# A change to a kernel

A Trainium2 kernel in raw Bass. Each change is traced through the code before it is run; then its result is given, and at the end why.

## The inputs

From the reference program:

~~~python
D_MODEL = 1024
BATCH = 1
SEQ = 1024
DEPTH = 1
RET_HEADS = 4
RET_HEAD_DIM = 128
RET_WIDTH = RET_HEADS * RET_HEAD_DIM
RET_CHUNK = 128
SWA_Q_HEADS = 8
SWA_KV_HEADS = 2
SWA_HEAD_DIM = 64
SWA_WIDTH = SWA_Q_HEADS * SWA_HEAD_DIM
SWA_KV_WIDTH = SWA_KV_HEADS * SWA_HEAD_DIM
WINDOW = 128
MIX_WIDTH = RET_WIDTH + SWA_WIDTH
IN_COLS = 4 * RET_WIDTH + SWA_WIDTH + 2 * SWA_KV_WIDTH
ROPE_THETA = 10000.0
PEER_HEADS = 8
PEER_N_KEYS = 128
PEER_N_EXPERTS = PEER_N_KEYS * PEER_N_KEYS
PEER_QUERY_DIM = 256
PEER_HALF = PEER_QUERY_DIM // 2
PEER_TOPK = 16
PEER_TOKEN_BLOCK = 128
LN_EPS = 1e-5
GN_EPS = 1e-6
ALPHA = (2.0 * DEPTH) ** 0.25
BETA = (8.0 * DEPTH) ** -0.25
NEG_INF = -1e30
kernel_name = "hymba_retnet_swa_peer_deepnorm"
_drawn_inputs = setup_inputs
def setup_inputs(seed: int = 0) -> dict:
    key = jax.random.key(seed)
    ks = jax.random.split(key, 13)
    f32 = jnp.float32
    col_scale = jnp.concatenate([
        jnp.ones((2 * RET_WIDTH,), f32),
        jnp.full((RET_WIDTH,), BETA, f32),
        jnp.ones((RET_WIDTH,), f32),
        jnp.ones((SWA_WIDTH + SWA_KV_WIDTH,), f32),
        jnp.full((SWA_KV_WIDTH,), BETA, f32),
    ])
    x = jax.random.normal(ks[0], (BATCH, SEQ, D_MODEL), f32)
    w_in = jax.random.normal(ks[1], (DEPTH, D_MODEL, IN_COLS), f32) * (D_MODEL ** -0.5) * col_scale
    ret_gn_w = 1.0 + 0.02 * jax.random.normal(ks[2], (DEPTH, RET_WIDTH), f32)
    swa_sinks = 0.5 * jax.random.normal(ks[3], (DEPTH, SWA_Q_HEADS), f32)
    w_out = jax.random.normal(ks[4], (DEPTH, MIX_WIDTH, D_MODEL), f32) * (MIX_WIDTH ** -0.5) * BETA
    ln1_w = 1.0 + 0.02 * jax.random.normal(ks[5], (DEPTH, D_MODEL), f32)
    ln1_b = 0.02 * jax.random.normal(ks[6], (DEPTH, D_MODEL), f32)
    w_pq = jax.random.normal(ks[7], (DEPTH, D_MODEL, PEER_HEADS * PEER_QUERY_DIM), f32) * (D_MODEL ** -0.5)
    peer_sub_keys = jax.random.normal(ks[8], (DEPTH, PEER_HEADS, 2, PEER_N_KEYS, PEER_HALF), f32) * (PEER_HALF ** -0.5)
    peer_u = jax.random.normal(ks[9], (DEPTH, PEER_N_EXPERTS, D_MODEL), f32) * (D_MODEL ** -0.5) * BETA
    peer_v = jax.random.normal(ks[10], (DEPTH, PEER_N_EXPERTS, D_MODEL), f32) * BETA
    ln2_w = 1.0 + 0.02 * jax.random.normal(ks[11], (DEPTH, D_MODEL), f32)
    ln2_b = 0.02 * jax.random.normal(ks[12], (DEPTH, D_MODEL), f32)
    return {"x": x, "w_in": w_in, "ret_gn_w": ret_gn_w, "swa_sinks": swa_sinks, "w_out": w_out,
            "ln1_w": ln1_w, "ln1_b": ln1_b, "w_pq": w_pq, "peer_sub_keys": peer_sub_keys,
            "peer_u": peer_u, "peer_v": peer_v, "ln2_w": ln2_w, "ln2_b": ln2_b}
def setup_inputs(seed=0):
    import zlib
    import numpy as np
    out = dict(_drawn_inputs(seed))
    spreads = {}
    factors = {'ret_gn_w': 5.7, 'swa_sinks': 8.0, 'ln2_w': 2.829, 'ln2_b': 2.887}
    for name, (base, spread) in spreads.items():
        noise = np.random.default_rng([zlib.crc32(name.encode()), seed]).standard_normal(out[name].shape)
        drawn = base * np.exp(spread * noise) if base else spread * noise
        out[name] = __import__('jax').numpy.asarray(drawn.astype(out[name].dtype))
    for name, factor in factors.items():
        out[name] = (out[name] * factor).astype(out[name].dtype)
    return out
~~~

## The kernel

This version passes the check below. Parts that the changes do not touch are left out, as marked.

~~~python
from contextlib import ExitStack
import numpy as np
import concourse.bass as bass
from concourse import mybir
F32 = mybir.dt.float32
F32R = mybir.dt.float32r
U32 = mybir.dt.uint32
ACT = mybir.ActivationFunctionType
ALU = mybir.AluOpType
AX = mybir.AxisListType
P = 128
D = 1024
T = 1024
KT = D // P
TB = T // P
RH, RD = 4, 128
RW = RH * RD
QH, KVH, SD = 8, 2, 64
G = QH // KVH
SW, SKV = QH * SD, KVH * SD
COLS = 4 * RW + SW + 2 * SKV
ALPHA = 2.0 ** 0.25
LN_EPS, GN_EPS = 1e-5, 1e-6
PH, NK, TOPK = 8, 128, 16
# ... lines 25 to 30 left out
GB = 2
DB = TB - GB
DT = DB * P
UB = 2
# ... lines 35 to 44 left out
def turns(eng, n, turn, last=1):
# ... lines 46 to 50 left out
class Chain:
    def __init__(self, eng, sem):
        self.eng, self.sem, self.n = eng, sem, 0
# ... lines 54 to 61 left out
def memory(nc, ctx):
    def sb(name, shape, dt=F32):
        return ctx.enter_context(nc.sbuf_tensor(name, shape, dt))
    def bank(name):
        return ctx.enter_context(nc.psum_tensor(name, [P, 512], F32))
# ... lines 67 to 80 stand in the diff
        w_hi = sb("w_hi", [P, 2, KT, 512], F32R)
        w_lo = sb("w_lo", [P, 2, KT, 512], F32R)
        rope = sb("rope", [P, TB, 2, RD // 2])
        rope64 = sb("rope64", [P, TB, 2, SD // 2])
        t_cos = sb("t_cos", [P, 512])
        t_sin = sb("t_sin", [P, 512])
        res = sb("res", [P, OUT, 512])
        ps = [bank(f"pp{i}") for i in range(NB)]
        x_here = [sem(f"x_here{k}") for k in range(KT)]
        w_here = [sem(f"w_here{k}") for k in range(KT)]
        rope_here = sem("rope_here")
        x_his, x_los = sem("x_his"), sem("x_los")
        w_his, w_los = sem("w_his"), sem("w_los")
        tile_done = sem("tile_done")
        res_act, res_dve = sem("res_act"), sem("res_dve")
        stored = [sem(f"stored{i}") for i in range(OUT)]
        own = sem("own_dve1")
        spent = [*x_here, *w_here, rope_here, x_his, x_los, w_his, w_los, tile_done, res_act, res_dve, *stored, own]
        tiles = [(c, tb) for c in range(len(chunks)) for tb in range(TB)]
        by_act = [chunks[c][0] in ("copy", "silu") for c, _ in tiles]
        def finished(n):
            return (res_act, sum(by_act[:n + 1])) if by_act[n] else (res_dve, n + 1 - sum(by_act[:n + 1]))
# ... lines 103 to 113 stand in the diff
                        for k in range(KT):
                            sp.wait_ge(w_los, c * KT + k + 1)
                            sp.dma_start(w_raw[:, k, 0:w], d["w_in"][:, k, c0:c0 + w]).then_inc(w_here[k], 16)
                    _, c0, w = chunks[c]
# ... lines 118 to 144 stand in the diff
                    w = chunks[c][2]
                    act.wait_ge(w_here[k], 16 * (c + 1))
# ... lines 147 to 156 stand in the diff
                    if by_act[n]:
                        act.wait_ge(tile_done, n + 1)
                        if n >= OUT:
                            act.wait_ge(stored[n % OUT], 16 * (n // OUT))
                        f = ACT.Silu if chunks[c][0] == "silu" else ACT.Copy
                        nc.scalar.activation(res[:, n % OUT, :], ps[n % NB][:], f).then_inc(res_act, 1)
            @block.gpsimd
            def _(pool):
                for c, (_, _, w) in enumerate(chunks):
                    for k in range(KT):
                        pool.wait_ge(w_his, c * KT + k + 1)
                        nc.gpsimd.tensor_tensor(w_lo[:, c % 2, k, 0:w], w_raw[:, k, 0:w],
                                                w_hi[:, c % 2, k, 0:w].bitcast(F32), ALU.subtract).then_inc(w_los, 1)
            @block.vector
            def _(v):
                chain = Chain(v, own)
                def rotate(src, out, cos, sin, heads, half):
                    n = heads * 2 * half
# ... lines 175 to 177 left out
                    o4 = out.rearrange("p (h a f) -> p h a f", h=heads, a=2)
                    cosb = bc(bc(cos, 1, 2), 1, heads)
                    sinb = bc(bc(sin, 1, 2), 1, heads)
                    nc.vector.tensor_tensor(c4, s4, cosb, ALU.mult)
# ... lines 182 to 191 stand in the diff
                        continue
                    kind = chunks[c][0]
                    v.wait_ge(tile_done, n + 1)
                    if n >= OUT:
                        v.wait_ge(stored[n % OUT], 16 * (n // OUT))
                    if finished(n)[1] > 1:
                        v.wait_ge(res_dve, finished(n)[1] - 1)
                    o = res[:, n % OUT]
                    if kind == "rot":
                        last = rotate(ps[n % NB][:], o, rope[:, tb, 0], rope[:, tb, 1], RH, RD // 2)
                    elif kind == "rot64":
                        last = rotate(ps[n % NB][:], o, rope64[:, tb, 0], rope64[:, tb, 1], QH, SD // 2)
                    else:
                        nc.vector.tensor_copy(o[:, SKV:2 * SKV], ps[n % NB][:, SKV:2 * SKV])
                        last = rotate(ps[n % NB][:, 0:SKV], o[:, 0:SKV], rope64[:, tb, 0], rope64[:, tb, 1],
                                      KVH, SD // 2)
                    last.then_inc(res_dve, 1)
    return spent
class Ahead:
    def __init__(self, nc, ctx):
        sb, _, sem = memory(nc, ctx)
        self.room = sb("room", [P, 2 * GROUP * T + 2 * D])
        self.taken = 0
        self.z_in = self.carve(GROUP, ZT)
        self.g_in = self.carve(DT // GT, GROUP * GT)
        self.LOADED = self.taken
        self.v_raw = [self.carve(D) for _ in range(2)]
        self.rows = [self.carve(D)]
# ... lines 220 to 225 stand in the diff
        self.taken = 0
        self.z_here, self.g_here = sem("ahead_z_here"), sem("ahead_g_here")
        self.v_here = [sem(f"v_here{e}") for e in range(2)]
        self.gelu_in, self.prod_in = sem("gelu_in"), sem("prod_in")
    def carve(self, *shape):
        n = int(np.prod(shape))
        piece = self.room[:, self.taken:self.taken + n]
        self.taken += n
        names = "abc"[:len(shape)]
        return piece.rearrange(f"p ({' '.join(names)}) -> p {' '.join(names)}", **dict(zip(names, shape)))
# ... lines 236 to 251 stand in the diff
        v_prev = room.carve(SKV)
        kz = sb("kz", [P, RH, P])
        retT = sb("retT", [P, RH, P])
        state = sb("state", [P, RH, P])
        stats, mv = room.carve(RH, 6), room.carve(RH, 2)
        gn_var, gn_rstd = sb("gn_var", [P, RH]), sb("gn_rstd", [P, RH])
        sm = room.carve(QH, 2 * P)
        mx, neg, sd = (room.carve(QH) for _ in range(3))
        sums, sink_e, den, rden = (room.carve(QH) for _ in range(4))
        pT = room.carve(QH, 2, P)
        ycat = room.carve(D)
        yT_hi, yT_lo = sb("yT_hi", [P, KT, P], F32R), sb("yT_lo", [P, KT, P], F32R)
        hr = room.carve(D)
        wo_raw = [wo_stage, hr, ln_w, ln_b]
        lstats, lmv = room.carve(2, 6), sb("lmv", [P, 2])
        l_var, l_rstd = sb("l_var", [P, 1]), sb("l_rstd", [P, 1])
        b = [bank(f"pa{i}") for i in range(8)]
# ... lines 269 to 277 stand in the diff
        kz_in, rqx_in, gate_in = sem("kz_in"), sem("rqx_in"), sem("gate_in")
        ret_s, swa_s, ret_sT = sem("ret_s"), sem("swa_s"), sem("ret_sT")
        ret_y, ret_kv = sem("ret_y"), sem("ret_kv")
# ... lines 281 to 288 left out
        kept = sem("kept")
        own, own_pool = sem("own_dve2"), sem("own_pool2")
        def parts(i):
            return not (isinstance(i, int) and i == TB), not (isinstance(i, int) and i == 0)
        with nc.Block() as block:
            @block.sync
            def _(sp):
                proj = d["proj"].rearrange("(n p) c -> n p c", p=P)
                x = d["x"].rearrange("(n p) c -> n p c", p=P)
                def load_qk(i):
                    for c in (slice(0, 2 * RW), slice(4 * RW, COLS - SKV)):
                        sp.dma_start(pj[:, c], proj[i][:, c]).then_inc(qk_here, 16)
                def load_v(i):
                    for c in (slice(2 * RW, 4 * RW), slice(COLS - SKV, COLS)):
                        sp.dma_start(pj[:, c], proj[i][:, c]).then_inc(v_here, 16)
                def load_wo(k):
                    sp.dma_start(wo_raw[k % 4][:], d["w_out"][:, k]).then_inc(wo_here[k % 4], 16)
                def turn(i):
                    front, back = parts(i)
                    more = front and not (isinstance(i, int) and i == TB - 1)
                    if more:
                        sp.wait_ge(ret_s, i + 1)
                        sp.wait_ge(kz_in, i + 1)
                        load_qk(i + 1)
                    if not back:
# ... lines 314 to 317 left out
                        sp.dma_start(ln_w[:], d["ln1_w"]).then_inc(norm_here, 16)
                        sp.dma_start(ln_b[:], d["ln1_b"]).then_inc(norm_here, 16)
                    if not front:
                        sp.wait_ge(kept, TB)
                        for p in range(2):
                            sp.dma_start(room.wq_raw[p], d["w_pq"][p]).then_inc(room.wq_here[p], 16)
                    if back:
                        sp.wait_ge(hTs, 2 * i)
                        sp.dma_start(d["h"][i - 1], hr[:]).then_inc(h_out, 16)
                    if front:
                        if back:
                            sp.wait_ge(h_out, 16 * i)
                        sp.dma_start(hr[:], x[i]).then_inc(x_here, 16)
# ... lines 331 to 341 stand in the diff
                turns(sp, TB + 1, turn, last=2)
                sp.wait_ge(h_out, 16 * TB)
            @block.tensor
            def _(pe):
                def project_out(i, a):
                    c = slice(a * 512, (a + 1) * 512)
# ... lines 348 to 353 left out
                def turn(i):
                    front, back = parts(i)
                    if front:
                        pe.wait_ge(qk_here, 32 * i + 32)
                        for out, c0 in ((RQ, 0), (RK, RW), (SQ, 4 * RW)):
                            for h in range(RH):
                                last = nc.tensor.transpose(out[:, h * P:(h + 1) * P],
                                                           pj[:, c0 + h * P:c0 + (h + 1) * P], ident[:])
                            last.then_inc(qkT, 1)
                        nc.tensor.transpose(SK[:, 0:P], pj[:, 4 * RW + SW:4 * RW + SW + SKV], ident[:]).then_inc(qkT, 1)
# ... lines 364 to 387 left out
                    if front:
                        pe.wait_ge(ret_sT, i + 1)
                        pe.wait_ge(rqx_in, i + 1)
                        pe.wait_ge(v_here, 32 * i + 32)
# ... lines 392 to 434 left out
                pe.wait_ge(ident_here, 16)
# ... lines 436 to 438 left out
            def _(act):
                def split_wo(ks):
                    for k in ks:
                        act.wait_ge(wo_here[k % 4], 16 * (k // 4 + 1))
                        nc.scalar.activation(wo_hi[:, k], wo_raw[k % 4][:], ACT.Copy).then_inc(wo_his, 1)
                def turn(i):
                    front, back = parts(i)
                    if front:
                        act.wait_ge(qkT, 4 * i + 1)
                        nc.scalar.activation(rqT[:].rearrange("p h t -> p (h t)"), RQ[:], ACT.Copy).then_inc(q_evac_a, 1)
                        act.wait_ge(qkT, 4 * i + 3)
                        nc.scalar.activation(sqT[:].rearrange("p h t -> p (h t)"), SQ[:], ACT.Copy).then_inc(q_evac_a, 1)
# ... lines 451 to 457 left out
                        for n in range(4):
                            act.wait_ge(pTs, 4 * i + n + 1)
                            nc.scalar.activation(pT[:, n * 2:n * 2 + 2].rearrange("p h a q -> p (h a q)"), b[n][:],
                                                 ACT.Copy).then_inc(pT_in, 1)
                        if not back:
                            split_wo(range(4, KT))
                    if back:
                        for n in range(2):
                            act.wait_ge(hTs, 2 * i - 1 + n)
                            nc.scalar.activation(hT_hi[:, 4 * n:4 * n + 4, bass.ds((i - 1) * P, P)],
                                                 HT[n][:].rearrange("p (k t) -> p k t", k=4), ACT.Copy).then_inc(hT_his, 1)
                    if front:
                        for n in range(2):
                            act.wait_ge(yTs, 2 * i + n + 1)
                            nc.scalar.activation(yT_hi[:, 4 * n:4 * n + 4].rearrange("p k t -> p (k t)"), YT[n][:],
                                                 ACT.Copy).then_inc(yT_his, 1)
                turns(act, TB + 1, turn)
            @block.gpsimd
            def _(pool):
                def split_wo(ks):
                    for k in ks:
                        pool.wait_ge(wo_his, k + 1)
                        nc.gpsimd.tensor_tensor(wo_lo[:, k], wo_raw[k % 4][:], wo_hi[:, k].bitcast(F32),
                                                ALU.subtract).then_inc(wo_los, 1)
                def turn(i):
                    front, back = parts(i)
                    if front:
                        pool.wait_ge(qk_here, 32 * i + 32)
# ... lines 486 to 490 left out
                        if not back:
                            pool.wait_ge(norm_here, 16)
                        pool.wait_ge(v_here, 32 * i + 32)
# ... lines 494 to 500 left out
                    if front:
                        pool.wait_ge(var_here, i + 1)
                        nc.gpsimd.tensor_tensor(gn_rstd[:], gn_var[:], minus_half[:], ALU.pow).then_inc(rstd_here, 1)
                        if not back:
                            split_wo(range(4, KT))
                            pool.wait_ge(norm_here, 48)
# ... lines 507 to 510 left out
                pool.wait_ge(const_here, 16 * 5)
                turns(pool, TB + 1, turn)
            @block.vector
            def _(v):
                chain = Chain(v, own)
                link = chain.link
                def turn(i):
                    front, back = parts(i)
                    if front:
                        wait(v, kept, i)
# ... lines 521 to 537 left out
                    if back:
                        v.wait_ge(x_here, 16 * i)
# ... lines 540 to 566 left out
                    if front:
# ... lines 568 to 584 left out
                        nc.vector.tensor_copy(skT[:, 0], skT[:, 1]).then_inc(kept, 1)
                    if back:
                        for n in range(2):
                            v.wait_ge(hT_his, 2 * i - 1 + n)
                            c = bass.ds((i - 1) * P, P)
                            nc.vector.tensor_tensor(hT_lo[:, 4 * n:4 * n + 4, c], HT[n][:].rearrange("p (k t) -> p k t", k=4),
                                                    hT_hi[:, 4 * n:4 * n + 4, c].bitcast(F32),
                                                    ALU.subtract).then_inc(hT_los, 1)
                    if front:
                        for n in range(2):
                            v.wait_ge(yT_his, 2 * i + n + 1)
                            nc.vector.tensor_tensor(yT_lo[:, 4 * n:4 * n + 4].rearrange("p k t -> p (k t)"), YT[n][:],
                                                    yT_hi[:, 4 * n:4 * n + 4].rearrange("p k t -> p (k t)").bitcast(F32),
                                                    ALU.subtract).then_inc(yT_los, 1)
                    if not back:
                        v.wait_ge(norm_here, 48)
# ... lines 601 to 605 left out
                v.wait_ge(const_here, 16 * 5)
                turns(v, TB + 1, turn)
class TopK:
    def __init__(self, nc, ctx, room):
        sb = memory(nc, ctx)[0]
        self.nc = nc
        self.places = sb("places", [P, TOPK])
        room.taken = room.AFTER_WQ
        self.s_cp = room.carve(2, 2, NK)
        self.s_left = room.carve(2, NK)
        self.cand, self.cand_left = room.carve(TOPK, TOPK), room.carve(TOPK * TOPK)
        self.pick = room.carve(2, 2 * TOPK, TOPK)
        assert room.taken <= room.LOADED
        self.top = sb("top", [P, 2, TOPK])
        self.ab = sb("ab", [P, 2, 2, TOPK], U32)
        self.top_i = sb("top_i", [P, 2, 2, PH, TOPK], U32)
        self.best, self.pos = sb("best", [P, 2, PH, TOPK]), sb("pos", [P, 2, PH, TOPK], U32)
        self.gap, self.gap_e = sb("gap", [P, 2, PH, TOPK]), sb("gap_e", [P, 2, PH, TOPK])
        self.gap_sum, self.gap_r = sb("gap_sum", [P, PH]), sb("gap_r", [P, PH])
        self.found = sb("found", [P, 2, 3, PH, TOPK])
# ... lines 626 to 634 left out
    def pairs(self, link, b, h):
        nc = self.nc
        link(nc.vector.tensor_tensor(self.cand[:], bc(self.top[:, 0], 2, TOPK), bc(self.top[:, 1], 1, TOPK), ALU.add))
        self.top16(link, self.cand[:].rearrange("p a b -> p (a b)"), self.cand_left[:],
                   self.best[:, b % 2, h], self.pos[:, b % 2, h])
    def gaps(self, b):
        best = self.best[:, b % 2]
        return self.nc.vector.tensor_tensor(self.gap[:, b % 2], best, bc(best[:, :, 0], 2, TOPK), ALU.subtract)
    def names(self, link, b, two):
        nc = self.nc
        hs = slice(2 * two, 2 * two + 2)
# ... lines 646 to 648 left out
        link(nc.vector.tensor_tensor(self.pick[:], bc(self.ab[:].rearrange("p a h k -> p a (h k)"), 3, TOPK),
                                     bc(bc(self.places[:], 1, 2 * TOPK), 1, 2), ALU.is_equal))
        for a in range(2):
            pick = self.pick[:, a].rearrange("p (h k) c -> p h k c", k=TOPK)
            last = nc.vector.tensor_tensor(pick, pick, bc(self.top_i[:, b % 2, a, hs], 2, TOPK), ALU.mult)
# ... lines 654 to 657 left out
        return self.nc.scalar.activation(self.gap_e[:, b % 2], self.gap[:, b % 2], ACT.Exp)
    def gates(self, link, b):
        nc = self.nc
        link(nc.vector.tensor_reduce(self.gap_sum[:], self.gap_e[:, b % 2], AX.X, ALU.add))
# ... lines 662 to 670 stand in the diff
        self.const_here = sem("const4")
        self.u_here = [sem(f"u_here{e}") for e in range(2)]
        self.u_hi_in = [sem(f"u_hi_in{e}") for e in range(2)]
        self.u_lo_in = [sem(f"u_lo_in{e}") for e in range(2)]
        self.nc = nc
    def hi(self, e):
        self.nc.scalar.activation(self.u_hi[e][:], self.u_raw[e][:], ACT.Copy).then_inc(self.u_hi_in[e], 1)
    def lo(self, e):
        self.nc.gpsimd.tensor_tensor(self.u_lo[e][:], self.u_raw[e][:], self.u_hi[e][:].bitcast(F32),
                                     ALU.subtract).then_inc(self.u_lo_in[e], 1)
def score(nc, d, hT_hi, hT_lo, tk, tiles, ahead):
    HT = T // 2
    with ExitStack() as ctx:
        sb, bank, sem = memory(nc, ctx)
        keysT = sb("keysT", [P, PAIRS, NK])
        w_raw = ahead.wq_raw
        w_hi = [sb(f"wq_hi{p}", [P, KT, P], F32R) for p in range(2)]
        w_lo = [sb(f"wq_lo{p}", [P, KT, P], F32R) for p in range(2)]
        qT = [sb(f"qT{p}", [P, T]) for p in range(2)]
# ... lines 690 to 693 left out
        w_here = ahead.wq_here
        w_his, w_los = sem("wq_his"), sem("wq_los")
# ... lines 696 to 698 left out
        own = sem("own_dve3")
        with nc.Block() as block:
            @block.sync
            def _(sp):
                def load(h):
                    for p in range(2):
                        wait(sp, w_los, 2 * h - 1 + p)
                        sp.dma_start(w_raw[p], d["w_pq"][2 * h + p]).then_inc(w_here[p], 16)
                sp.dma_start(keysT[:], d["keysT"]).then_inc(keys_here, 16)
# ... lines 708 to 714 stand in the diff
            @block.tensor
            def _(pe):
                def query(h, p, a):
                    if a == 0:
                        pe.wait_ge(w_los, 2 * h + p + 1)
                    c = slice(a * HT, (a + 1) * HT)
                    for k in range(KT):
                        nc.tensor.matmul(q_ps[p][a][:], w_hi[p][:, k], hT_hi[:, k, c], start=(k == 0), stop=False)
                        nc.tensor.matmul(q_ps[p][a][:], w_hi[p][:, k], hT_lo[:, k, c], start=False, stop=False)
                        last = nc.tensor.matmul(q_ps[p][a][:], w_lo[p][:, k], hT_hi[:, k, c],
                                                start=False, stop=(k == KT - 1))
                    last.then_inc(q_done, 1)
                def scores(h, p):
                    for a in range(2):
                        pe.wait_ge(q_act, 4 * h + 2 * p + a + 1)
                        wait(pe, s_act, 4 * h)
                        for n in range(4):
                            tb = 4 * a + n
                            last = nc.tensor.matmul(s_ps[p][a][:, n * P:(n + 1) * P], qT[p][:, tb * P:(tb + 1) * P],
# ... lines 734 to 747 left out
            def _(act):
                def split_w(h, p):
                    act.wait_ge(w_here[p], 16 * h + 16)
                    wait(act, q_done, 4 * h - 2 + 2 * p)
                    nc.scalar.activation(w_hi[p][:], w_raw[p], ACT.Copy).then_inc(w_his, 1)
                def query(h, p, a):
                    act.wait_ge(q_done, 4 * h + 2 * p + a + 1)
                    nc.scalar.activation(qT[p][:, a * HT:(a + 1) * HT], q_ps[p][a][:], ACT.Copy).then_inc(q_act, 1)
                def scores(h, p, a):
# ... lines 757 to 759 left out
                    nc.scalar.activation(s_out[:, 4 * a:4 * a + 4, p], s_ps[p][a][:].rearrange("p (t k) -> p t k", k=NK),
                                         ACT.Copy).then_inc(s_act, 1)
                def turn(h):
# ... lines 763 to 773 left out
                    else:
                        act.wait_ge(tiles.u_here[0], 16)
# ... lines 776 to 784 left out
                act.wait_ge(s_stored, 16 * PH)
            @block.gpsimd
            def _(pool):
                pool.wait_ge(tiles.u_hi_in[0], 1)
                tiles.lo(0)
            @block.vector
            def _(v):
                chain = Chain(v, own)
                link = chain.link
                def split_w(h, p):
                    v.wait_ge(w_his, 2 * h + p + 1)
                    nc.vector.tensor_tensor(w_lo[p][:], w_raw[p], w_hi[p][:].bitcast(F32),
                                            ALU.subtract).then_inc(w_los, 1)
# ... lines 798 to 817 left out
                for p in range(2):
                    split_w(0, p)
                v.wait_ge(places_here, 16)
                for h in range(PH):
                    turn(h)
def experts_in(nc, d, hT_hi, hT_lo, tk, tiles, ahead):
    CUT = ZT - 2 * P
    Q = PH // 2
# ... lines 826 to 829 left out
    GATE_BLOCKS = list(range(UB, TB)) + list(range(GB, UB))
    DOT_BLOCKS = [0] + list(range(GB, UB)) + list(range(1, GB))
    FIRST = TB - DB
    PRODUCTS_AT = [28, 28, 29, 29, 30, 31][:ZB]
    with ExitStack() as ctx:
        sb, bank, sem = memory(nc, ctx)
        ident, iota = tiles.ident, tiles.iota
        u_raw, u_hi, u_lo = tiles.u_raw, tiles.u_hi, tiles.u_lo
        z_sb = [sb(f"z_sb{e}", [P, ZT]) for e in range(2)]
        s_in = [sb(f"s_in{j}", [P, 2, NK]) for j in range(2)]
        iT, gT = sb("iT", [P, 2, P]), sb("gT", [P, P])
        hot = [sb(f"hot{g}", [P, 2, 4, NK]) for g in range(2)]
        hot1_g = [sb(f"hot1_g{g}", [P, 4, NK]) for g in range(2)]
# ... lines 843 to 849 stand in the diff
        g_ps = [ctx.enter_context(nc.psum_tensor(f"g_ps{g}", [P, 4, NK], F32)) for g in range(2)]
        near = ctx.enter_context(nc.psum_tensor("near", [P, 512], F32))
        iota_ps = near[:, 0:NK]
        const_here, u_here, u_hi_in, u_lo_in = tiles.const_here, tiles.u_here, tiles.u_hi_in, tiles.u_lo_in
# ... lines 854 to 869 left out
        own = sem("own_dve4")
# ... lines 871 to 885 left out
        with nc.Block() as block:
            @block.sync
            def _(sp):
# ... lines 889 to 892 left out
                for m in range(Q * TB):
                    for j in range(2):
                        if m < Q * (TB - 2):
                            wait(sp, s_taken[j], m)
                            sp.dma_start(s_in[j][:], scores[2 * m + j + 2 * PH].rearrange(
# ... lines 898 to 902 left out
                    if moved < UB and own_rows(m // Q, m % Q * 8).start > PH * TOPK * (moved - 1):
# ... lines 904 to 917 left out
                    elif n == 2:
                        for e in range(2):
                            sp.dma_start(ahead.v_raw[e][:], d["v"][e]).then_inc(ahead.v_here[e], 16)
                    elif n == 3:
                        for b in range(2):
                            sp.wait_ge(g_stored[b], 16 * Q * DB // 2)
                        sp.dma_start(ahead.g_in[:, last_chunks], gates[:, last_chunks, 0:GROUP * GT]
# ... lines 925 to 931 stand in the diff
                        pe.wait_ge(u_lo_in[e], i + 1)
                        wait(pe, z_read[e], 2 * i)
                    else:
                        wait(pe, z_read[1 - e], 2 * ((tile + 1) // 2))
                    cols = slice(UB * P, UB * P + CUT) if a == 0 else slice(UB * P + CUT, T)
                    o = z_ps[e][a]
                    for k in range(KT):
                        nc.tensor.matmul(o, u_hi[e][:, k], hT_hi[:, k, cols], start=(k == 0), stop=False)
                        nc.tensor.matmul(o, u_hi[e][:, k], hT_lo[:, k, cols], start=False, stop=False)
                        last = nc.tensor.matmul(o, u_lo[e][:, k], hT_hi[:, k, cols], start=False, stop=(k == KT - 1))
# ... lines 942 to 949 left out
                for s in range(TB):
                    for k in range(SLOTS):
# ... lines 952 to 954 left out
                        if k == 0 and s >= FIRST:
                            b = GATE_BLOCKS[s - FIRST]
                            pe.wait_ge(found_in, b - 1 if b >= UB else TB - 1)
# ... lines 958 to 963 left out
            def _(act):
# ... lines 965 to 976 left out
                def take_gates(step):
# ... lines 978 to 982 left out
                    nc.scalar.activation(g_sb[b][:, :, 4 * n:4 * n + 4].rearrange("p i t -> p t i"), g_ps[g][:],
                                         ACT.Copy).then_inc(g_read[g], 1)
# ... lines 985 to 988 left out
                for s in range(TB):
                    for k in range(SLOTS):
# ... lines 991 to 998 left out
                        nc.scalar.activation(z_sb[e][:, c], z_ps[e][a], ACT.Copy).then_inc(z_read[e], 1)
# ... lines 1000 to 1008 left out
                        if UB > GB and s == TB - 2 and k == SLOTS - 6:
                            act.wait_ge(row_used, 2 * PH * TOPK)
                            nc.scalar.activation(kept[:, 2], ahead.z_rows[:, GB], ACT.Gelu).then_inc(late_gelu, 1)
# ... lines 1012 to 1024 left out
            def _(pool):
                def split_u(tile):
                    e, i = tile % 2, tile // 2
                    pool.wait_ge(u_hi_in[e], i + 1)
                    tiles.lo(e)
                def gather(i):
                    b, slot, r = DOT_BLOCKS[i // (PH * TOPK)], i % (PH * TOPK), i % RING
# ... lines 1032 to 1038 left out
                for s in range(TB):
                    for k in range(SLOTS):
# ... lines 1041 to 1046 left out
                        for i in own_rows(s, k):
                            if i + EARLY < UB * PH * TOPK:
                                gather(i + EARLY)
            @block.vector
# ... lines 1051 to 1057 stand in the diff
                    nc.vector.tensor_copy(ahead.picked_g[:, b], found[:, 2])
                    if b >= GB:
                        nc.vector.tensor_copy(kept[:, 0:2], found[:, 0:2])
                    link(nc.vector.scalar_tensor_tensor(ahead.picked[:, b], found[:, 0], float(NK), found[:, 1],
                                                        ALU.mult, ALU.add))
                    nc.vector.engine_nop().then_inc(picked_in, 1)
                def top_piece(s, q, n):
                    b, m, j, piece = s + 2, s * Q + q, n // 3, n % 3
                    if j < 2:
# ... lines 1067 to 1073 left out
                        else:
                            tk.pairs(link, b, h)
                            if h == PH - 1:
# ... lines 1077 to 1087 left out
                def dot(i):
# ... lines 1089 to 1091 left out
                    if slot == 0:
                        v.wait_ge(h_here, 16 * (i // (PH * TOPK) + 1))
# ... lines 1094 to 1140 left out
def experts_out(nc, d, ahead):
    RING, EARLY = 4, 3
    ROWS = GB * PH * TOPK
    with ExitStack() as ctx:
        sb, bank, sem = memory(nc, ctx)
# ... lines 1146 to 1159 left out
        v_here = ahead.v_here
# ... lines 1161 to 1168 left out
        added = [sem(f"added{b}") for b in range(GB)]
        var_in, rstd_in, y_in, stored = (
            sem("var_in"), sem("rstd_in"), sem("y_in"), sem("stored5"))
        own, own_pool = sem("own_dve5"), sem("own_pool5")
# ... lines 1173 to 1190 left out
        with nc.Block() as block:
            @block.sync
            def _(sp):
# ... lines 1194 to 1198 left out
                def load_v(r, first=0):
                    for i in range(first, GROUP):
                        wait(sp, v_lo_in[i % 2], 2 * r + i // 2)
                        sp.dma_start(v_raw[i % 2][:], d["v"][GROUP * r + i]).then_inc(v_here[i % 2], 16)
# ... lines 1203 to 1212 left out
                for n, tb in enumerate(finish_order):
                    sp.wait_ge(y_in, n + 1)
                    sp.dma_start(d["out"][tokens(tb)], y[:, tb]).then_inc(stored, 16)
                sp.wait_ge(stored, 16 * TB)
# ... lines 1217 to 1244 left out
            def _(act):
# ... lines 1246 to 1253 left out
                def split_v(r, i):
                    act.wait_ge(v_here[i % 2], 16 * (2 * r + i // 2 + 1))
                    nc.scalar.activation(v_hi[r % 2][:, i], v_raw[i % 2][:], ACT.Copy).then_inc(v_hi_in[i % 2], 1)
# ... lines 1257 to 1264 left out
                nc.scalar.activation(a_rows[:], ahead.z_rows[:, 0:GB], ACT.Gelu).then_inc(rows_gelu, 1)
# ... lines 1266 to 1279 left out
            def _(pool):
                def gather(i):
                    b, slot = i % GB, i // GB
                    if i >= RING:
                        was = i - RING
                        pool.wait_ge(added[was % GB], was // GB + 1)
# ... lines 1286 to 1304 left out
            def _(v):
# ... lines 1306 to 1330 left out
                def lo(r, s):
                    v.wait_ge(a_hi_in, DB * r + s + 1)
                    nc.vector.tensor_tensor(a_view(a_lo, s), (z_view if s >= SKIP else gate_view)(r, s),
                                            a_view(a_hi, s).bitcast(F32), ALU.subtract).then_inc(a_lo_in, 1)
                def add(r, s):
                    for a in range(2):
# ... lines 1337 to 1339 left out
                        nc.vector.tensor_tensor(y[:, GB + s, c], y_ps[n % 8][:], y[:, GB + s, c], ALU.add).then_inc(
                            y_read, 1)
                def split_v(r, i):
                    v.wait_ge(v_hi_in[i % 2], 2 * r + i // 2 + 1)
                    nc.vector.tensor_tensor(v_lo[r % 2][:, i], v_raw[i % 2][:], v_hi[r % 2][:, i].bitcast(F32),
                                            ALU.subtract).then_inc(v_lo_in[i % 2], 1)
# ... lines 1346 to 1354 left out
                link(nc.vector.tensor_tensor(a_rows[:], a_rows[:], ahead.picked_g[:, 0:GB], ALU.mult))
# ... lines 1356 to 1358 left out
                for r in range(1, NG):
                    for s in range(DB):
# ... lines 1361 to 1369 left out
                        if r == NG - 1 and s % 2 and s // 2 < GB:
                            v.wait_ge(added[s // 2], PH * TOPK)
                            finish(s // 2)
                    lo(r, DB - 1)
                for s in range(DB):
                    add(NG - 1, s)
# ... lines 1376 to 1390 stand in the diff
def tables():
    f = np.float32
    pos = np.arange(T, dtype=f)
    def rope(dim):
        inv = f(1.0) / (f(10000.0) ** (np.arange(0, dim, 2, dtype=f) / f(dim)))
        ang = pos[:, None] * inv[None, :]
        both = np.stack([np.cos(ang), np.sin(ang)], axis=1).astype(f)
        return np.ascontiguousarray(both.reshape(TB, P, 2, dim // 2).transpose(1, 0, 2, 3))
# ... lines 1399 to 1405 left out
    return {
# ... lines 1407 to 1411 left out
        "ident": np.eye(P, dtype=f),
        "iota": np.broadcast_to(np.arange(P, dtype=f), (P, P)).copy(),
# ... lines 1414 to 1416 left out
def kernel(x, w_in, ret_gn_w, swa_sinks, w_out, ln1_w, ln1_b, w_pq, peer_sub_keys,
# ... lines 1418 to 1427 left out
    cols = np.concatenate([np.arange(4 * RW)] + [4 * RW + h * SD + np.arange(SD) for h in heads]
# ... lines 1429 to 1453 left out
~~~

## The check

Each version is built for the chip and then run in the instruction-level simulator with its race detector on. The run must end, and the outputs must be finite and agree with the reference within bounds. A version can fail by a data race, a semaphore race, a deadlock, NaN or inf, wrong values, a read of memory that it has not written, or a refusal by the build. The simulator fills memory that was never written with NaN and refuses most reads of bytes that still belong to an earlier tile.

## Change 1, to the kernel above

~~~diff
--- before.py
+++ after.py
@@ -67,14 +67,16 @@
     def sem(name):
         return ctx.enter_context(nc.semaphore(name))
     return sb, bank, sem
-def project(nc, d):
+def project(nc, d, room):
     chunks = [("rot", 0, 512), ("rot", 512, 512), ("copy", 1024, 512), ("silu", 1536, 512),
               ("rot64", 2048, 512), ("kv", 2560, 256)]
     NB = 4
     OUT = 3
+    WAVE = 3
+    HALF = T // 2
     with ExitStack() as ctx:
         sb, bank, sem = memory(nc, ctx)
-        x_raw = sb("x_raw", [P, KT, T])
+        x_raw = room.x_raw
         x_hi = sb("x_hi", [P, KT, T], F32R)
         x_lo = sb("x_lo", [P, KT, T], F32R)
         w_raw = sb("w_raw", [P, KT, 512])
@@ -103,11 +105,15 @@
         with nc.Block() as block:
             @block.sync
             def _(sp):
+                proj = d["proj"].rearrange("(n p) c -> n p c", p=P)
+                for k in range(KT):
+                    sp.dma_start(x_raw[:, k, 0:HALF], d["xT"][:, k, 0:HALF]).then_inc(x_here[k], 16)
+                    sp.dma_start(w_raw[:, k], d["w_in"][:, k, 0:512]).then_inc(w_here[k], 16)
                 sp.dma_start(rope[:], d["rope"]).then_inc(rope_here, 16)
                 sp.dma_start(rope64[:], d["rope64"]).then_inc(rope_here, 16)
                 for k in range(KT):
-                    sp.dma_start(x_raw[:, k], d["xT"][:, k]).then_inc(x_here[k], 16)
-                    sp.dma_start(w_raw[:, k], d["w_in"][:, k, 0:512]).then_inc(w_here[k], 16)
+                    sp.dma_start(x_raw[:, k, HALF:T], d["xT"][:, k, HALF:T]).then_inc(x_here[k], 16)
+                sp.dma_start(room.ident[:], d["ident"]).then_inc(room.ident_here, 16)
                 for n, (c, tb) in enumerate(tiles):
                     if tb == 0 and c + 1 < len(chunks):
                         _, c0, w = chunks[c + 1]
@@ -118,27 +124,44 @@
                     sp.wait_ge(*finished(n))
                     sp.dma_start(d["proj"][tb * P:(tb + 1) * P, c0:c0 + w],
                                  res[:, n % OUT, 0:w]).then_inc(stored[n % OUT], 16)
+                    if (c, tb) == (len(chunks) - 1, 4):
+                        sp.wait_ge(x_los, 2 * KT)
+                        for i in range(OUT):
+                            sp.wait_ge(stored[i], 16 * len(range(i, n - 3, OUT)))
+                        for here, both in ((room.qk_here, (slice(0, 2 * RW), slice(4 * RW, COLS - SKV))),
+                                           (room.v_here0, (slice(2 * RW, 4 * RW), slice(COLS - SKV, COLS)))):
+                            for cols in both:
+                                sp.dma_start(room.pj[:, cols], proj[0][:, cols]).then_inc(here, 16)
                 for i in range(OUT):
                     sp.wait_ge(stored[i], 16 * len(range(i, len(tiles), OUT)))
             @block.tensor
             def _(pe):
-                for n, (c, tb) in enumerate(tiles):
+                def slice_of(n, k):
+                    c, tb = tiles[n]
                     w = chunks[c][2]
+                    if c == 0 and tb == TB // 2:
+                        pe.wait_ge(x_los, KT + k + 1)
+                    if tb == 0:
+                        if c == 0:
+                            pe.wait_ge(x_los, k + 1)
+                        pe.wait_ge(w_los, c * KT + k + 1)
+                    xh = x_hi[:, k, tb * P:(tb + 1) * P]
+                    xl = x_lo[:, k, tb * P:(tb + 1) * P]
+                    wh, wl = w_hi[:, c % 2, k, 0:w], w_lo[:, c % 2, k, 0:w]
+                    o = ps[n % NB][:, 0:w]
+                    nc.tensor.matmul(o, xh, wh, start=(k == 0), stop=False)
+                    nc.tensor.matmul(o, xh, wl, start=False, stop=False)
+                    last = nc.tensor.matmul(o, xl, wh, start=False, stop=(k == KT - 1))
+                    if k == KT - 1:
+                        last.then_inc(tile_done, 1)
+                for k in range(KT):
+                    for n in range(WAVE):
+                        slice_of(n, k)
+                for n in range(WAVE, len(tiles)):
                     if n >= NB:
                         pe.wait_ge(*finished(n - NB))
                     for k in range(KT):
-                        if tb == 0:
-                            if c == 0:
-                                pe.wait_ge(x_los, k + 1)
-                            pe.wait_ge(w_los, c * KT + k + 1)
-                        xh = x_hi[:, k, tb * P:(tb + 1) * P]
-                        xl = x_lo[:, k, tb * P:(tb + 1) * P]
-                        wh, wl = w_hi[:, c % 2, k, 0:w], w_lo[:, c % 2, k, 0:w]
-                        o = ps[n % NB][:, 0:w]
-                        nc.tensor.matmul(o, xh, wh, start=(k == 0), stop=False)
-                        nc.tensor.matmul(o, xh, wl, start=False, stop=False)
-                        last = nc.tensor.matmul(o, xl, wh, start=False, stop=(k == KT - 1))
-                    last.then_inc(tile_done, 1)
+                        slice_of(n, k)
             @block.scalar
             def _(act):
                 def split_w(c, k):
@@ -147,10 +170,13 @@
                     if c >= 2:
                         act.wait_ge(tile_done, TB * (c - 1))
                     nc.scalar.activation(w_hi[:, c % 2, k, 0:w], w_raw[:, k, 0:w], ACT.Copy).then_inc(w_his, 1)
-                for k in range(KT):
-                    act.wait_ge(x_here[k], 16)
-                    nc.scalar.activation(x_hi[:, k], x_raw[:, k], ACT.Copy).then_inc(x_his, 1)
-                    split_w(0, k)
+                for half in range(2):
+                    t = slice(half * HALF, half * HALF + HALF)
+                    for k in range(KT):
+                        act.wait_ge(x_here[k], 16 * half + 16)
+                        nc.scalar.activation(x_hi[:, k, t], x_raw[:, k, t], ACT.Copy).then_inc(x_his, 1)
+                        if half == 0:
+                            split_w(0, k)
                 for n, (c, tb) in enumerate(tiles):
                     if c + 1 < len(chunks):
                         split_w(c + 1, tb)
@@ -182,10 +208,12 @@
                     chain.link(nc.vector.tensor_tensor(n4, s4, sinb, ALU.mult))
                     chain.link(nc.vector.tensor_tensor(o4[:, :, 0], c4[:, :, 0], n4[:, :, 1], ALU.subtract))
                     return nc.vector.tensor_tensor(o4[:, :, 1], c4[:, :, 1], n4[:, :, 0], ALU.add)
-                for k in range(KT):
-                    v.wait_ge(x_his, k + 1)
-                    nc.vector.tensor_tensor(x_lo[:, k], x_raw[:, k], x_hi[:, k].bitcast(F32),
-                                            ALU.subtract).then_inc(x_los, 1)
+                for half in range(2):
+                    t = slice(half * HALF, half * HALF + HALF)
+                    for k in range(KT):
+                        v.wait_ge(x_his, half * KT + k + 1)
+                        nc.vector.tensor_tensor(x_lo[:, k, t], x_raw[:, k, t], x_hi[:, k, t].bitcast(F32),
+                                                ALU.subtract).then_inc(x_los, 1)
                 v.wait_ge(rope_here, 32)
                 for n, (c, tb) in enumerate(tiles):
                     if by_act[n]:
@@ -220,6 +248,13 @@
         self.picked = self.carve(UB, PH * TOPK).bitcast(U32)
         self.picked_g, self.z_rows = self.carve(UB, PH * TOPK), self.carve(UB, PH * TOPK)
         self.taken = 0
+        self.x_raw = self.carve(KT, T)
+        self.taken = 0
+        self.wo_stage, self.pj = self.carve(D), self.carve(COLS)
+        self.AFTER_PJ = self.taken
+        self.ident = sb("ident", [P, P])
+        self.ident_here, self.qk_here, self.v_here0 = sem("ident_here"), sem("qk_here"), sem("pj_v_here")
+        self.taken = 0
         self.wq_raw = [self.carve(KT, P) for _ in range(2)]
         self.AFTER_WQ = self.taken
         self.wq_here = [sem(f"wq_here{p}") for p in range(2)]
@@ -236,16 +271,16 @@
 def attend(nc, d, hT_hi, hT_lo, room, spent):
     with ExitStack() as ctx:
         sb, bank, sem = memory(nc, ctx)
-        ident = sb("ident", [P, P])
+        ident = room.ident
         decayT, xi = sb("decayT", [P, RH, P]), sb("xi", [P, RH, P])
         zeta = sb("zeta", [P, RH])
         masks = sb("masks", [P, 2, 2 * P])
         gn_w, sinks = sb("gn_w", [P, RW]), sb("sinks", [P, QH])
         ln_w, ln_b = sb("ln_w", [P, D]), sb("ln_b", [P, D])
         wo_hi, wo_lo = sb("wo_hi", [P, KT, D], F32R), sb("wo_lo", [P, KT, D], F32R)
-        wo_stage = room.carve(D)
+        wo_stage, pj = room.wo_stage, room.pj
+        room.taken = room.AFTER_PJ
         minus_half = sb("minus_half", [P, RH])
-        pj = room.carve(COLS)
         rqT, rqxT, rkT = sb("rqT", [P, RH, P]), sb("rqxT", [P, RH, P]), sb("rkT", [P, RH, P])
         sqT = sb("sqT", [P, QH // 2, P])
         skT = sb("skT", [P, 2, P])
@@ -269,9 +304,9 @@
         RQ, RK, SQ, SK = b[3], b[4], b[5], b[0]
         RS, Y, KV = b[4], b[5], b[4]
         PV, YT, MIX, HT = b[0], b[1:3], b[6:8], b[6:8]
-        ident_here, const_here, norm_here = sem("ident_here"), sem("const_here"), sem("norm_here")
+        ident_here, const_here, norm_here = room.ident_here, sem("const_here"), sem("norm_here")
         wo_here = [sem(f"wo_here{j}") for j in range(4)]
-        qk_here, v_here, x_here, h_out = sem("qk_here"), sem("v_here"), sem("x_here"), sem("h_out")
+        qk_here, v_here, x_here, h_out = room.qk_here, room.v_here0, sem("x_here"), sem("h_out")
         wo_his, wo_los = sem("wo_his"), sem("wo_los")
         ready = sem("ready")
         qkT, q_evac_a, q_evac_v = sem("qkT"), sem("q_evac_a"), sem("q_evac_v")
@@ -331,11 +366,8 @@
                     if more:
                         sp.wait_ge(kept, i + 1)
                         load_v(i + 1)
-                sp.dma_start(ident[:], d["ident"]).then_inc(ident_here, 16)
-                load_qk(0)
                 for t, n in ((zeta, "zeta"), (xi, "xi"), (decayT, "decayT"), (masks, "masks"), (sinks, "sinks")):
                     sp.dma_start(t[:], d[n]).then_inc(const_here, 16)
-                load_v(0)
                 sp.dma_start(gn_w[:], d["gn_w"]).then_inc(norm_here, 16)
                 for k in range(4):
                     load_wo(k)
@@ -662,9 +694,9 @@
         link(nc.vector.reciprocal(self.gap_r[:], self.gap_sum[:]))
         link(nc.vector.tensor_tensor(self.found[:, b % 2, 2], self.gap_e[:, b % 2], bc(self.gap_r[:], 2, TOPK), ALU.mult))
 class ExpertTiles:
-    def __init__(self, nc, ctx):
+    def __init__(self, nc, ctx, room):
         sb, _, sem = memory(nc, ctx)
-        self.ident, self.iota = sb("ident4", [P, P]), sb("iota", [P, P])
+        self.ident, self.iota = room.ident, sb("iota", [P, P])
         self.u_raw = [sb(f"u_raw{e}", [P, KT, P]) for e in range(2)]
         self.u_hi = [sb(f"u_hi{e}", [P, KT, P], F32R) for e in range(2)]
         self.u_lo = [sb(f"u_lo{e}", [P, KT, P], F32R) for e in range(2)]
@@ -708,7 +740,6 @@
                 sp.dma_start(tk.places[:], d["iota"][:, 0:TOPK]).then_inc(places_here, 16)
                 with sp.Fori(1, PH) as h:
                     load(h)
-                sp.dma_start(tiles.ident[:], d["ident"]).then_inc(tiles.const_here, 16)
                 sp.dma_start(tiles.iota[:], d["iota"]).then_inc(tiles.const_here, 16)
                 for e in range(2):
                     sp.dma_start(tiles.u_raw[e][:], d["uT"][e]).then_inc(tiles.u_here[e], 16)
@@ -843,7 +874,7 @@
         g_sb = [sb(f"g_sb{b}", [P, NK, GT]) for b in range(2)]
         rows_in = ahead.rows + [sb(f"u_rows{i}", [P, D]) for i in range(RING - len(ahead.rows))]
         h_own = sb("h_own", [P, D])
-        kept = sb("kept", [P, 3, PH * TOPK])
+        kept = sb("kept", [P, 3, PH * TOPK]) if UB > GB else None
         z_first, z_rest = [bank(f"z_first{e}") for e in range(2)], bank("z_rest")
         z_ps = [[z_first[e][:, 0:CUT], z_rest[:, e * 2 * P:(e + 1) * 2 * P]] for e in range(2)]
         h_ps = ctx.enter_context(nc.psum_tensor("h_ps", [P, D], F32))
@@ -925,7 +956,7 @@
                                      ).then_inc(ahead.g_here, 16)
             @block.tensor
             def _(pe):
-                pe.wait_ge(const_here, 32)
+                pe.wait_ge(const_here, 16)
                 def z_half(tile, a):
                     e, i = tile % 2, tile // 2
                     if a == 0:
@@ -1051,7 +1082,7 @@
             def _(v):
                 chain = Chain(v, own)
                 link = chain.link
-                v.wait_ge(const_here, 32)
+                v.wait_ge(const_here, 16)
                 nc.vector.tensor_copy(iota_ps, iota[:])
                 def keep_picked(b):
                     found = tk.found[:, b % 2].rearrange("p a h k -> p a (h k)")
@@ -1376,15 +1407,15 @@
                     v.wait_ge(y_read, BANKS * (NG - 1) + 2 * s + 2)
                     finish(GB + s)
 def build(nc, d):
-    spent = project(nc, d)
     with ExitStack() as ctx:
         ahead = Ahead(nc, ctx)
+        spent = project(nc, d, ahead)
         with ExitStack() as inner:
             hT_hi = inner.enter_context(nc.sbuf_tensor("hT_hi", [P, KT, T], F32R))
             hT_lo = inner.enter_context(nc.sbuf_tensor("hT_lo", [P, KT, T], F32R))
             attend(nc, d, hT_hi, hT_lo, ahead, spent)
             tk = TopK(nc, inner, ahead)
-            tiles = ExpertTiles(nc, inner)
+            tiles = ExpertTiles(nc, inner, ahead)
             score(nc, d, hT_hi, hT_lo, tk, tiles, ahead)
             experts_in(nc, d, hT_hi, hT_lo, tk, tiles, ahead)
         experts_out(nc, d, ahead)
~~~

### Trace

**Step 1, the hunks.**
- `project(nc, d, room)` takes `room`. `WAVE = 3` and `HALF = 512` appear, and `x_raw` becomes a piece of the room.
- SP: `xT` is loaded in two halves on `x_here[k]`, `ident` loads here, and after tile (5, 4) proj block 0 goes into `room.pj`.
- PE: tiles 0 to 2 are interleaved over k, and the second half waits at tb = 4.
- ACT and DVE: the splits of x run by halves.
- `Ahead`: gains `x_raw`, `wo_stage`, `pj`, `AFTER_PJ`, `ident` and three semaphores.
- `attend`: uses these and drops its own loads of `ident`, qk 0 and v 0.
- `ExpertTiles`: `ident` comes from the room, its second load goes, and `const_here` waits fall from 32 to 16.
- `kept` in `experts_in` becomes conditional.
- `build`: `Ahead` is made before `project`.

**Step 2, space and carving.** Does `x_raw` fit the room? `load_v` waits `2 * r + i // 2` for i below `GROUP`, which points to GROUP = 4. The room then has 2·4·1024 + 2048 = 10240 floats, and `carve(KT, T)` takes 8192.
In project the bytes per partition are: x_hi, x_lo, w_hi, w_lo 131072; w_raw 16384; rope 4096; rope64 2048; t_cos and t_sin 4096; res 6144; room 40960; ident 512. The sum is 205312, or 200.5 KiB, against about 208 KiB usable. It fits with 7.5 KiB left.
In attend `ident` only moves. In `experts_out` it adds 512 bytes to a total that cannot be formed from the printed lines.

**Step 3, offsets in attend.** Formerly `wo_stage` began at 0 and `pj` at 1024. Now `self.taken = 0` is followed by the same two carves, giving [0, 1024) and [1024, 3840). `room.taken = room.AFTER_PJ` continues at 3840, so later pieces keep their places. The name `pj_v_here` does not collide with `v_here0` and `v_here1`.

**Step 4, the first loads of x.** SP issues, for k = 0..7, `x_raw[:, k, 0:HALF]` with `.then_inc(x_here[k], 16)` and a `w_raw` load. It then issues two rope loads, and for k = 0..7 `x_raw[:, k, HALF:T]` with the same `.then_inc(x_here[k], 16)`. No `sp.wait_ge` stands among them. ACT runs `act.wait_ge(x_here[k], 16 * half + 16)`: for half 0 it waits for 16, for half 1 for 32.
Can 16 on `x_here[0]` be reached while the first half of slice 0 is incomplete? Both DMAs cover 128 partitions, so each is spread over 16 engines, each posting +1.
The Trainium skill's page "DMA: Bandwidth & Descriptors" says that two DMAs in flight on one semaphore can fill each other's count, and that completion is not FIFO per issuing engine. Engine 0 may have posted for both halves while engine 15 has posted for neither; 16 is then reachable with partitions of the first half missing.

**Step 5, does anything order the two DMAs?** The second-half issue would have to follow ACT's passing of `x_here[k] >= 16`, or an SP wait on that semaphore. The first SP wait printed in the new order stands inside `for n, (c, tb) in enumerate(tiles)`, namely `sp.wait_ge(w_los, c * KT + k + 1)`, after all sixteen x loads. The distance in the queue for k = 0 is 7 other x loads, 8 w loads and 2 rope loads, which is likelihood and not order. For k = 7 only one w load, two rope loads and seven second halves lie between.
The data regions themselves are disjoint, but ACT's read of `x_raw[:, k, 0:512]` rests on a count that either DMA can supply. Unlike this, the wait for 32 is sound, since it is the full total. This is a fault on the printed lines.

**Step 6, neighbouring shared semaphores.** `w_here[k]` gets its second load only after `w_los` reaches k + 1, which follows ACT's wait, so it stays ordered. `rope_here` is waited at 32, its total. `qk_here` and `v_here0` take two increments and are waited at 32 for turn 0. The per-slice and per-slot semaphores elsewhere keep one unfinished DMA for each intermediate wait, or two whose total it takes.

**Step 7, the early load of proj block 0.** At n = 44, `16 * len(range(i, n - 3, OUT))` uses range(i, 41, 3): 14, 14 and 13 stores, covering tiles 0 to 40. The last column chunk of block 0 is tile 40. Does store 43 share `stored[1]` with an unfinished store 40? DVE waits `stored[43 % 3] >= 16 * 14` before it writes tile 43, and SP waits `finished(43)` before it stores. So store 40 landed first. Tile 41 gates 38, and 42 gates 39, likewise.

**Step 8, `pj` over `x_raw`.** `pj` covers slices k = 1, 2 and most of 3. SP waits `x_los >= 2 * KT` = 16, the last DVE subtract; DVE had waited `x_his` up to 16, so ACT's reads are covered too. No project instruction reads `x_raw` later.

**Step 9, PE order.** For k = 0 tile 0 waits `x_los` 1 and `w_los` 1, and tiles 1 and 2 follow in queue order. k = 7 waits for 8 and each tile increments `tile_done` once, in order 0, 1, 2. Tile 3 uses the untouched bank 3, and tile 4 waits `finished(0)`. At tile 4, k = 0..7 wait for 9..16. The three open groups lie in three banks, so no `first_mm` clears another's bits. ACT and DVE finish both halves before they evacuate, and nothing in those halves waits on a tile. No cycle appears.

**Step 10, `ident`, `const_here` and `kept`.** PE waits `ident_here >= 16` in attend before any use, and its later use follows that on the same engine. `const_here` receives only iota's 16, and both printed waits ask 16. With UB = GB = 2 the printed `kept` uses are guarded by `if b >= GB` and `UB > GB`. How `spent` is cleared is in left-out lines; the new semaphores are not in that list.

**Step 11, weighing.** The only finding is step 4's: ACT's wait for 16 on `x_here[k]` with a second, unordered 16-increment DMA on the same semaphore. It belongs to the start of the kernel and precedes everything else. The forecast is that the detector reports a semaphore race there; the doubt is whether the simulator treats same-queue loads as completing in order.

Verdict before the run: it fails with a semaphore race (chance of passing: 21 in 100).

### Result

The version failed with a semaphore race.

~~~text
SemaphoreRace: SP (I-70) increments semaphore 111:x_here0 from 16 to 32 and is not ordered after Activation (I-1531)'s wait for it >= 16, which can be met by SP (I-52) (incremented it to 16) and also by this update: on hardware the wait may pass after either.
~~~

## Trying a fix

Steps 4 and 5 found it: I-52 and I-70 are the half loads of slice 0 on `x_here0`, and I-1531 is ACT's wait for 16. The repair must order each second increment after its first; a wait on SP does so without a new semaphore.

~~~diff
--- before.py
+++ after.py
@@ -113,4 +113,5 @@
                 sp.dma_start(rope64[:], d["rope64"]).then_inc(rope_here, 16)
                 for k in range(KT):
+                    sp.wait_ge(x_here[k], 16)
                     sp.dma_start(x_raw[:, k, HALF:T], d["xT"][:, k, HALF:T]).then_inc(x_here[k], 16)
                 sp.dma_start(room.ident[:], d["ident"]).then_inc(room.ident_here, 16)
~~~

Each second half is now issued after the 16 increments of its first half, the ones that ACT's first wait counts. That order makes the later update safe, and 32 remains the full total. The new SP waits depend only on loads already issued, so they add no cycle, and space and semaphores are unchanged. The doubt is a hidden fault in the early `pj` load, the moved `ident` or the left-out lines that clear `spent`. Chance of passing: 82 in 100.

The patched version passed the check.

The pass confirms that SP's wait closes the race; the patched version was not run on a chip. The patch cures the fault, because each second increment now follows the 16 that ACT's first wait counts. It gives up the overlap of a slice's two half loads. "The repair must order each second increment after its first" is too narrow: ordering each second increment after ACT's first wait, or giving the second halves a separate semaphore, would also do.

## Why change 1 failed

An increment that a wait did not count is safe when it is ordered after the wait or after the increments that the wait counted. The Trainium skill's page "DMA: Bandwidth & Descriptors" gives the base: only the full total shows that all data has landed. Before the change, one load per slice fed `x_here[k]`.

A chip can be harmed: ACT may read part of a first half before it lands.

The trace in hindsight. Steps 4 and 5 decided it, and they hold. The result settles step 11's doubt: the simulator does not take same-queue loads as completing in order. The recounts hold: 205312 bytes with the inferred GROUP = 4, 14, 14 and 13 stores, and `x_los` 9 to 16 at tile 4. The pass of the patched version raises no objection to the early `pj` load or the `ident` move, though neither was tested alone. Step 2 left `experts_out` unsummed, step 10 left the clearing of `spent` open, and step 6 covered the other semaphores in one general sentence.

To carry over. When one load is split into several DMAs on the same semaphore, check each wait below the total: the later DMA's increment must be ordered after that wait or after the increments that it counts, or the later DMA needs its own semaphore.
